# A change to a kernel

A Trainium2 kernel in Tile. Each change is traced through the code before it is run; then its result is given, and at the end why.

## The inputs

From the reference program:

~~~python
D_MODEL = 1024
BATCH = 1
SEQ = 256
DEPTH = 2
DEC_BATCH = 1
DEC_SEQ = 32
PAST_LEN = 512
CHUNK = 64
N_MIXERS = 2
N_A_LAYERS = (DEPTH + 1) // 2
N_B_LAYERS = DEPTH // 2
LRU_WIDTH = D_MODEL
LRU_HEADS = 8
LRU_BLOCK = LRU_WIDTH // LRU_HEADS
LRU_CONV_WIDTH = 4
LRU_C = 8.0
CF_CONV_WIDTH = 31
PEER_HEADS = 8
PEER_NKEYS = 128
PEER_NEXPERTS = PEER_NKEYS * PEER_NKEYS
PEER_DK = 256
PEER_TOPK = 16
PEER_BLOCK = 256
EPS = 1e-6
kernel_name = "hybrid_rglru_conformer_peer_stream"
_first_inputs = setup_inputs
_narrow_inputs = setup_inputs
~~~

The reference program's inputs, by name, type and shape:

~~~text
x_prompt: float32 [1, 256, 1024]
x_sample: float32 [1, 32, 1024]
c_prompt: float32 [1, 1024]
c_sample: float32 [1, 1024]
state_lru_h: float32 [1, 1, 1024]
state_lru_conv: float32 [1, 1, 3, 1024]
state_dwconv: float32 [1, 1, 30, 1024]
ada_w: float32 [2, 1024, 6144]
ada_b: float32 [2, 6144]
norm_mix: float32 [2, 1024]
norm_ffn: float32 [2, 1024]
norm_final: float32 [1024]
lru_w_in: float32 [1, 1024, 2048]
lru_b_in: float32 [1, 2048]
lru_conv_w: float32 [1, 4, 1024]
lru_conv_b: float32 [1, 1024]
lru_gate_a_w: float32 [1, 8, 128, 128]
lru_gate_a_b: float32 [1, 1024]
lru_gate_x_w: float32 [1, 8, 128, 128]
lru_gate_x_b: float32 [1, 1024]
lru_lambda: float32 [1, 1024]
lru_w_out: float32 [1, 1024, 1024]
lru_b_out: float32 [1, 1024]
cf_w_pw1: float32 [1, 1024, 2048]
cf_b_pw1: float32 [1, 2048]
cf_dw_w: float32 [1, 31, 1024]
cf_dw_b: float32 [1, 1024]
cf_ln_g: float32 [1, 1024]
cf_ln_b: float32 [1, 1024]
cf_w_pw2: float32 [1, 1024, 1024]
cf_b_pw2: float32 [1, 1024]
peer_w_q: float32 [2, 1024, 2048]
peer_k1: float32 [2, 128, 128]
peer_k2: float32 [2, 128, 128]
peer_u: float32 [2, 16384, 1024]
peer_v: float32 [2, 16384, 1024]
~~~

## The kernel

This version passes the check below. Parts that the changes do not touch are left out, as marked.

~~~python
import math
from contextlib import ExitStack
import concourse.bass as bass
import concourse.tile as tile
from concourse import mybir
from concourse.masks import make_identity
from concourse._compat import with_exitstack
F32 = mybir.dt.float32
F32R = mybir.dt.float32r
I32 = mybir.dt.int32
U32 = mybir.dt.uint32
AF = mybir.ActivationFunctionType
# ... lines 13 to 16 left out
P = 128
# ... lines 18 to 22 left out
NE = 16384
# ... lines 24 to 26 left out
ET = NE // P
# ... lines 28 to 34 left out
BIG = ET * NP
NB = 2
@with_exitstack
def trunk_kernel(ctx: ExitStack, tc: tile.TileContext, I: dict, O: list):
# ... lines 39 to 41 left out
    const = ctx.enter_context(tc.tile_pool(name="const", bufs=1))
    bigp = ctx.enter_context(tc.tile_pool(name="bigp", bufs=1))
    strm = ctx.enter_context(tc.tile_pool(name="strm", bufs=2))
    work = ctx.enter_context(tc.tile_pool(name="work", bufs=2))
    psA = ctx.enter_context(tc.tile_pool(name="psA", bufs=4, space=PSUM))
    psB = ctx.enter_context(tc.tile_pool(name="psB", bufs=4, space=PSUM))
    drp = ctx.enter_context(tc.tile_pool(name="drp", bufs=1, space=DRAM))
# ... lines 49 to 69 left out
    iota = const.tile([P, P], F32, name="iota")
    G.iota(iota, [[1, P]], base=0, channel_multiplier=0, allow_small_or_imprecise_dtypes=True)
    offs = const.tile([P, TOPK], F32, name="offs")
    for i in range(TOPK):
        G.memset(offs[:, i:i + 1], float(OFF[i]))
    dmask = const.tile([P, 32], F32, name="dmask")
    V.tensor_tensor(dmask, ident[:, 0:32], ident[:, 32:64], op=ALU.add)
    V.tensor_tensor(dmask, dmask, ident[:, 64:96], op=ALU.add)
    V.tensor_tensor(dmask, dmask, ident[:, 96:128], op=ALU.add)
    vec_items = []
    vcol = {}
    def vec(name, ap, rows):
        vcol[name] = sum(r for _, _, r in vec_items)
        vec_items.append((name, ap, rows))
    def flat(name):
        ap = I[name]
        return ap.rearrange(" ".join("abcdef"[:len(ap.shape)]) + " -> (" + " ".join("abcdef"[:len(ap.shape)]) + ")")
    def fvec(name, lo=0, n=None, key=None):
        ap = flat(name)
        n = ap.shape[0] if n is None else n
        vec(key or name, ap[lo:lo + n].rearrange("(r p) -> r p", p=P), n // P)
    fvec("c_prompt")
    fvec("c_sample")
    fvec("norm_mix")
    fvec("ada_b")
    for n in ("lru_b_in", "lru_conv_w", "lru_conv_b", "lru_gate_a_b", "lru_gate_x_b", "lru_lambda", "lru_b_out",
              "state_lru_h", "state_lru_conv", "norm_ffn", "norm_final", "cf_b_pw1", "cf_dw_b", "cf_ln_g", "cf_ln_b",
              "cf_b_pw2"):
        fvec(n)
    nrows = sum(r for _, _, r in vec_items)
    nvt = -(-nrows // P)
    vecT = const.tile([P, nvt * P], F32, name="vecT")
    vec_rows = {}
    def load_vec(b, eng):
        rt = vec_rows[b] = scr[:, 2048 + b * P:2048 + (b + 1) * P]
        if nrows < (b + 1) * P:
            V.memset(rt, 0.0)
        r0 = 0
        for name, ap, rows in vec_items:
            lo, hi = max(r0, b * P), min(r0 + rows, (b + 1) * P)
            if lo < hi:
                eng.dma_start(rt[lo - b * P:hi - b * P], ap[lo - r0:hi - r0])
            r0 += rows
    def finish_vec(b):
        pt = bank()
        TE.transpose(pt[:, :P], vec_rows[b], ident)
        V.tensor_copy(vecT[:, b * P:(b + 1) * P], pt[:, :P])
    def vc(name, j=0, n=1):
        return vecT[:, vcol[name] + j:vcol[name] + j + n]
    GRP = ((0, 0, NP), (1, NP, T))
    def v8(off, w=T):
# ... lines 121 to 131 stand in the diff
            self.ops, self.pos, self.last, self.step, self.group = ops, 0, None, -1, group
    items = []
    threads = []
    budget = {"V": 0.0, "S": 0.0, "G": 0.0}
    CAP = {"V": 2.6, "S": 2.6, "G": 2.0}
    rate = {"next": 0}
    def run_threads(n):
        started = {}
        for th in list(threads):
            if th.group is not None:
                k = started.get(th.group[0], 0)
                if k >= th.group[1]:
                    continue
                started[th.group[0]] = k + 1
            while th.pos < len(th.ops):
                op = th.ops[th.pos]
                eng, cost, fn = op[:3]
                if eng == "R":
                    if n < rate["next"]:
                        break
                    rate["next"] = max(rate["next"], n) + cost
                    th.pos += 1
                    continue
                if eng == "C":
                    if not fn():
                        break
                    th.pos += 1
                    continue
                hop = op[3] if len(op) > 3 else (0 if eng == th.last or th.last is None else 1)
                if n < th.step + hop:
                    break
                if eng in budget:
                    if budget[eng] < min(cost, CAP[eng]):
                        break
                    budget[eng] -= cost
                else:
                    for e in budget:
                        budget[e] += cost
                fn()
                th.last, th.step = eng, n
                th.pos += 1
            if th.pos == len(th.ops):
                threads.remove(th)
                if th.group is not None:
                    started[th.group[0]] -= 1
    def drain_threads():
        while threads:
            for e in budget:
                budget[e] = 1e9
            run_threads(drain_threads.n)
            drain_threads.n += 8
        for e in budget:
            budget[e] = 0.0
        rate["next"] = 0
    drain_threads.n = 1 << 30
    def run_stream():
        N = len(items)
        rings, first = {}, {}
        for k, main in enumerate(items):
# ... lines 191 to 199 stand in the diff
            it = items[k]
            f = getattr(it, what)
            if f is not None:
# ... lines 203 to 225 stand in the diff
            if not 0 <= n < N:
                continue
            stage(n, "pe")
            it = items[n]
            for e, u in zip("VSG", it.use):
                budget[e] = min(CAP[e], budget[e] + it.tpe + sum(x.tpe for x in it.extra) - u)
# ... lines 232 to 238 stand in the diff
    def mm3(ps, w, a, n):
        k = 0
        for wi, ais in ((0, (0, 1)), (1, (0,))):
            for c in range(C):
                for ai in ais:
# ... lines 244 to 256 stand in the diff
                    nc.sync.dma_start(r3[32 * q:32 * q + 32],
                                      col[q * 256:(q + 1) * 256].rearrange("(b d) f -> d b f", d=32))
            else:
                nc.sync.dma_start(r3, col.rearrange("(c p) f -> p c f", p=P))
        def split():
            st["w"] = split_w(st["raw"], pool)
# ... lines 263 to 270 stand in the diff
    ring_pos = {}
    def ada_unit(l, u, ring, pre=None, now=False):
        st = {}
        out = []
        for k in range(C):
            pos = ring_pos[ring[0]] = ring_pos.get(ring[0], -1) + 1
            def load(k=k, pos=pos):
                st[k] = bview(ring[1] + pos % ring[2] * 1024, 1024)
                nc.sync.dma_start(st[k], I["ada_w"][l, k * P:(k + 1) * P, u * D:(u + 1) * D])
            def pe(k=k):
                if k == 0:
                    st["ps"] = bank(True)
                for j in range(2):
                    g = k % 2 * 2 + j
                    TE.matmul(st["ps"][32 * g:32 * g + 32, :], scT[:, k, :], st[k][:, j * 512:(j + 1) * 512],
                              start=(k < 2), stop=(k >= C - 2))
            out.append(Item(load, pe, tpe=0.5, ring=(ring[0], ring[2]), pre=pre if k == 0 else None))
        def tr(m):
            def f():
                TE.transpose(st["ps"][:, m * P:(m + 1) * P], st["row", m % 2], ident)
            return f
        def cp(m):
            def f():
                row = st["row", m % 2] = work.tile([P, P], F32, tag="vrow", name="arow")
                S.copy(row, st["ps"][:, m * P:(m + 1) * P])
            return f
        def fin():
            src = st["ps"].rearrange("p (m r h w) -> p r h m w", m=4, r=2, h=2)
            b = vc("ada_b", l * 48 + u * 8, 8).rearrange("p (h m) -> p h m", h=2)
            for g in range(2):
                dst = adaT[l][:, g, u * 8:(u + 1) * 8].rearrange("p (h m) -> p h m", h=2)
                V.tensor_tensor(dst, src[:, 0, :, :, g], b, op=ALU.add)
                V.tensor_tensor(dst, src[:, 1, :, :, g], dst, op=ALU.add)
        def post():
            if now:
                for m in range(4):
                    cp(m)()
                    tr(m)()
                fin()
            else:
                threads.append(Thread([("S", 0.2, cp(0)), ("S", 0.2, cp(1)), ("P", 0.15, tr(0)), ("P", 0.15, tr(1)),
                                       ("S", 0.2, cp(2)), ("S", 0.2, cp(3)), ("P", 0.15, tr(2)), ("P", 0.15, tr(3)),
                                       ("V", 0.4, fin)]))
        out[-1].post = post
        return out
    def ada(l, g, which, c):
        return adaT[l][:, g, which * 8 + c:which * 8 + c + 1]
    def ada8(l, g, which):
        return adaT[l][:, g, which * 8:which * 8 + 8]
    def sq_mm(ps, src8, sq8, c):
        S.activation(sq8[:, c, :], src8[:, c, :], AF.Square)
# ... lines 322 to 330 left out
        ps = bank()
# ... lines 332 to 335 left out
    def mod_scale(l, gname, sc):
        for g, lo, hi in GRP:
            V.scalar_tensor_tensor(modA[:, g], ada8(l, g, sc), 1.0, vc(gname, l * C, C), op0=ALU.add, op1=ALU.mult)
    def sample_mod(l, x8, r, out8, sh, lo=NP):
        bc = [P, C, NS]
        o = out8[:, :, lo:lo + NS]
# ... lines 342 to 344 left out
    def split_hi(src8, c, lo=0, hi=T):
        S.copy(rnd8[0][:, c, lo:hi], src8[:, c, lo:hi])
    def split_lo(src8, c, lo=0, hi=T):
        V.tensor_tensor(rnd8[1][:, c, lo:hi], src8[:, c, lo:hi], rnd8[0][:, c, lo:hi].bitcast(F32), op=ALU.subtract)
# ... lines 349 to 361 left out
    def to_blocks(fn, dst8, src8, c, lo, hi):
        q, bh = c // 2, c % 2
        for b4 in range(4):
            i0 = slice(32 * b4, 32 * b4 + 32)
            fn(dst8[32 * q:32 * q + 32, 4 * bh + b4, lo:hi], src8[i0, c, lo:hi], b4, i0)
    shp = const.tile([P, 2, C], F32, name="shp")
    def residual(l, x8, tmp8, xm8, ps, c, which, bname, stat):
        for g, lo, hi in GRP:
            V.tensor_scalar(tmp8[:, c, lo:hi], ps[:, lo:hi], vc(bname, c), ada(l, g, which, c),
# ... lines 371 to 406 left out
    eidx = work.tile([P, NS], U32, name="eidx", bufs=1)
    gsel = work.tile([P, NS], F32, name="gsel", bufs=1)
    zs = work.tile([P, NS], F32, name="zs", bufs=1)
    smx = work.tile([P, 2 * HEADS + 2], F32, name="smx", bufs=1)
    gz = big.rearrange("p (i t) -> p i t", t=NP)
    HK = HEADS * TOPK
    def peer_items(l, st, x8, sq8, hT8, hp8, rep8, ada_list):
# ... lines 414 to 417 left out
        def keys():
            kr = [scr[:, 3072 + i * P:3072 + (i + 1) * P] for i in range(2)]
            pt = {}
            def load():
                for i, n in enumerate(("peer_k1", "peer_k2")):
                    nc.sync.dma_start(kr[i], I[n][l])
# ... lines 424 to 427 left out
            return Thread([("D", 0, load), ("P", 0.2, tr, 4),
                           ("V", 0.3, lambda: V.tensor_copy(kT.rearrange("p n k -> p (n k)"), pt[0][:, :2 * P]))])
        st["keys"] = keys
        def begin():
# ... lines 432 to 436 left out
            def lo(b):
# ... lines 438 to 443 left out
            staggered((0, scale), (1, hi), (2, lo))
# ... lines 445 to 486 left out
        def wq_post(h, half):
            def post(ps):
                k = 2 * h + half
                q = scr[:, 1152 + half * T:1152 + (half + 1) * T]
                sc = scr[:, 1728 + half * 256:1728 + half * 256 + 256].rearrange("p (a k) -> p a k", a=2)
                S.copy(q, ps[:, :T])
                def scores():
                    pt = st["sc", k] = bank()
                    for tt in range(2):
                        TE.matmul(pt[:, tt * P:(tt + 1) * P], q[:, tt * P:(tt + 1) * P], kT[:, half],
                                  start=True, stop=True)
                    if k == 0:
                        st["ss"] = bank(True)
                    j = h // 2
                    o = (half * 2 + h % 2) * P
                    TE.matmul(st["ss"][32 * j:32 * j + 32, o:o + P], q[:, NP:T], kT[:, half], start=True, stop=True)
                def ev():
                    S.copy(sc.rearrange("p a k -> p (a k)"), st.pop(("sc", k))[:, :2 * P])
                def top():
                    top16(*[(vals[half][:, tt * HEADS + h], idxs[half][:, tt * HEADS + h], sc[:, tt])
                            for tt in range(2)])
                ops = [("P", 0.7, scores), ("S", 0.35, ev), ("V", 1.4, top)]
                if k == 15:
                    ops += [("S", 0.5, lambda: S.copy(ssc.rearrange("p i h k -> p (i h k)"), st.pop("ss")))]
                    for i in range(2):
                        ops.append(("V", 1.4, lambda i=i: top16(
                            *[(vals[i][:, 2 * HEADS + hl], idxs[i][:, 2 * HEADS + hl], ssc[:, i, hl])
                              for hl in range(2)])))
                    ops.append(("V", 0, start_select))
                threads.append(Thread(ops))
            return post
        def select_ops():
# ... lines 519 to 608 left out
            def ev(tt):
                def f():
                    pt = st.pop(("slot", tt))
# ... lines 612 to 624 left out
        def gate_ops(g):
# ... lines 626 to 650 left out
            def ev():
# ... lines 652 to 656 left out
                if nz < ET:
# ... lines 658 to 671 left out
        def z_item(i):
            s = {}
            def load():
                s["raw"] = raw_tile()
                r3 = s["raw"].rearrange("p (e d) -> p e d", e=4)
                rows = U[l, i * P:(i + 1) * P]
                for q in range(4):
                    nc.sync.dma_start(r3[32 * q:32 * q + 32],
                                      rows[:, q * 256:(q + 1) * 256].rearrange("(eb ee) d -> ee eb d", eb=4))
            def prep():
                s["ut"] = strm.tile([P, 1024], F32, tag="ut", name="ut", bufs=2)
                V.transpose(s["ut"].rearrange("p (b e n) -> p e b n", b=8, e=4),
                            s["raw"].rearrange("p (e b n) -> p e b n", e=4, b=8))
            def split():
                pool_lo = lo_on_pool(i)
                it.use = (1.5, 1.3, 2.4) if pool_lo else (2.6, 1.3, 0)
                s["w"] = split_w(s["ut"], pool_lo)
# ... lines 689 to 692 left out
            def post():
                ps = st["zb"].rearrange("p (i t) -> p i t", i=2)
                nt = st["nt"]
                dst = gz[:, i - 1:i + 1, :]
                if nt < NP:
                    S.activation(dst[:, :, nt:], ps[:, :, nt:], AF.Gelu_apprx_tanh)
                if nt:
                    S.activation(ps[:, :, :nt], ps[:, :, :nt], AF.Gelu_apprx_tanh)
                    V.tensor_tensor(dst[:, :, :nt], ps[:, :, :nt], dst[:, :, :nt], op=ALU.mult)
                st["nz"] = i + 1
            it = Item(load, pe, prep=prep, split=split, post=post if i % 2 else None, tpe=2.9)
            return it
        hs_v = scr[:, 2 * D:3 * D]
        lz = scr[:, 2 * D:3 * D].rearrange("p (s t) -> p s t", s=NS)
        fin = {}
        def s_up(s):
            gt = scr[:, (s % 2) * D:(s % 2 + 1) * D]
            def ga():
                if s == 0:
                    nc.sync.dma_start(hs_v, hsave)
                G.indirect_dma_start(out=gt, out_offset=None, in_=Uf,
                                     in_offset=bass.IndirectOffsetOnAxis(ap=eidx[:, s:s + 1], axis=0))
            def dot():
                V.scalar_tensor_tensor(gt, gt, 1.0, hs_v, op0=ALU.mult, op1=ALU.mult, accum_out=zs[:, s:s + 1])
            ops = [("R", 1.6, None), ("G", 0.1, ga), ("V", 1.3, dot, 2)]
            if s == NS - 1:
                def act():
                    S.activation(zs, zs, AF.Gelu_apprx_tanh)
                def mid():
                    V.tensor_tensor(zs, zs, gsel, op=ALU.mult)
                    V.tensor_tensor(lz, dmask.unsqueeze(1).to_broadcast([P, NS, NS]),
                                    zs.unsqueeze(2).to_broadcast([P, NS, NS]), op=ALU.mult)
                    for j in range(NS):
                        threads.append(Thread(s_down(j), group=("down%d" % l, 2)))
                ops += [("S", 0.2, act, 2), ("V", 1.4, mid, 2)]
            return ops
        def s_down(s):
            gt = scr[:, (s % 2) * D:(s % 2 + 1) * D]
            def ga():
                G.indirect_dma_start(out=gt, out_offset=None, in_=Vf,
                                     in_offset=bass.IndirectOffsetOnAxis(ap=eidx[:, s:s + 1], axis=0))
            def mm():
                if s == 0:
                    st["sps"] = bank()
                for half in range(2):
                    g = 2 * (s % 2) + half
                    TE.matmul(st["sps"][32 * g:32 * g + 32, :], lz[:, s], gt[:, half * 512:(half + 1) * 512],
                              start=(s < 2), stop=(s >= NS - 2))
            ops = [("R", 1.6, None), ("G", 0.1, ga), ("P", 0.9, mm, 3)]
            if s == NS - 1:
                ops += fin["sample"]
            return ops
        acc = [[None, None], [None, None]]
        wsp = {}
# ... lines 747 to 753 stand in the diff
                    assert st["nt"] == NP
                if i % 2 == 0 and i:
                    split_gz()
                s["w"] = split_w(s["raw"])
            def split_gz():
                o = (i // 2 % 4) * 2 * NP
                w = wsp[i // 2] = [r[:, o:o + 2 * NP] for r in rnd]
                src = gz[:, i:i + 2, :].rearrange("p i t -> p (i t)")
                S.copy(w[0], src)
                V.tensor_tensor(w[1], src, w[0].bitcast(F32), op=ALU.subtract)
            def pe():
                if i == 0:
                    for tt in range(2):
                        for half in range(2):
                            acc[tt][half] = bank(True)
                w = wsp[i // 2]
                order = [(b, aa, tt) for b, aa in ((0, (0, 1)), (1, (0,))) for tt in range(2)]
                if i == ET - 1:
                    order.sort(key=lambda o: o[2])
                for b, aa, tt in order:
                    if True:
                        c0 = (i % 2) * NP + tt * P
                        for a in aa:
# ... lines 777 to 783 stand in the diff
            z = z_item(i)
            if i == 0:
                z.pre = begin
            out.append(z)
            if 1 <= i <= HEADS:
                for half in range(2):
                    out.append(dense_item(I["peer_w_q"][l], 2 * i - 2 + half, wq_post(i - 1, half), perm=True,
                                          pool=True))
            elif i:
# ... lines 793 to 800 stand in the diff
        sq, r = scr[:, 0:C * NS].rearrange("p (c t) -> p c t", c=C), scr[:, C * NS:(C + 1) * NS]
        def ev():
            S.copy(tm, st["sps"])
        def tr():
            s["pt"] = bank()
            for c in range(4):
                TE.transpose(s["pt"][:, c * P:(c + 1) * P], tm[:, c * P:(c + 1) * P], ident)
        def up():
            red = scr[:, 3328:3328 + 256].rearrange("p (c h t) -> p c h t", c=4, h=2)
            src = s["pt"].rearrange("p (c b h t) -> p c b h t", c=4, b=2, h=2)
            V.tensor_copy(red, src[:, :, 0])
            V.tensor_tensor(red, red, src[:, :, 1], op=ALU.add)
            for k in range(C):
                V.scalar_tensor_tensor(x8[:, k, NP:T], red[:, k % 4, k // 4], ada(l, 1, 5, k), x8[:, k, NP:T],
                                       op0=ALU.mult, op1=ALU.add)
        def mm():
            s["ps"] = bank()
            for c in range(C):
                TE.matmul(s["ps"][:, :NS], ones, sq[:, c, :], start=(c == 0), stop=(c == C - 1))
        return [("S", 0.5, ev), ("P", 0.6, tr), ("V", 1.5, up),
                ("S", 0.4, lambda: S.activation(sq, x8[:, :, NP:T], AF.Square)), ("P", 0.6, mm),
                ("S", 0.3, lambda: S.activation(r, s["ps"][:, :NS], AF.Sqrt, bias=eps)),
                ("V", 0.3, lambda: V.reciprocal(r, r)), ("X", 0, lambda: done(r), 0)]
    tst = const.tile([P, 8], F32, name="tst")
    def rows_of(col8, dst, o=512):
        s = {}
        def diag(h):
            def f():
                s["d"] = scr[:, o:o + 512]
                for c in range(4):
                    V.tensor_scalar(s["d"][:, c * P:(c + 1) * P], ident, col8[:, 4 * h + c:4 * h + c + 1], None,
                                    op0=ALU.mult)
            return f
        def mm(h):
            def f():
                s["ps"] = bank()
                TE.matmul(s["ps"], ones, s["d"], start=True, stop=True)
            return f
        def ev(h):
            return lambda: S.activation(dst[:, h * 512:(h + 1) * 512], s["ps"], AF.Copy, scale=float(D))
        return [op for h in range(2) for op in (("V", 0.9, diag(h)), ("P", 0.9, mm(h)), ("S", 0.5, ev(h)))]
    def token_rows(x8, xt):
        s = {}
        def tr(tt, h):
            def f():
                s["ps"] = bank()
                for c in range(4):
                    TE.transpose(s["ps"][:, c * P:(c + 1) * P], x8[:, 4 * h + c, tt * P:(tt + 1) * P], ident)
            return f
        def ev(tt, h):
            return lambda: S.copy(xt[:, tt, h * 512:(h + 1) * 512], s["ps"])
# ... lines 852 to 866 left out
    def with_ada(its, units):
        for k, it in enumerate(its):
            n = 2 if 3 <= k < 10 else 1
            it.extra = units[:n]
            del units[:n]
        for it in its[2 * C:]:
            it.post_first = True
# ... lines 874 to 945 left out
    def rec_post(c):
        def post(ps):
            S.activation(XP[:, c, PO:PO + NP], ps[:, :NP], AF.Identity, bias=vc("lru_b_in", C + c))
            S.activation(XP[:, c, SO:SO + NS], ps[:, NP:T], AF.Identity, bias=vc("lru_b_in", C + c))
            def conv():
                for lo, hi, o0 in ((0, NP, PO), (NP, T, SO)):
                    n = hi - lo
                    V.tensor_scalar(XC[:, c, lo:hi], XP[:, c, o0 - 3:o0 - 3 + n], vc("lru_conv_w", c),
                                    vc("lru_conv_b", c), op0=ALU.mult, op1=ALU.add)
                    for k in range(1, 4):
                        V.scalar_tensor_tensor(XC[:, c, lo:hi], XP[:, c, o0 - 3 + k:o0 - 3 + k + n],
                                               vc("lru_conv_w", k * C + c), XC[:, c, lo:hi], op0=ALU.mult, op1=ALU.add)
            s = {}
            def gates():
                for n in range(2):
                    s[n] = bank()
                    TE.matmul(s[n][:, :T], GW[:, n, c], XC[:, c, :], start=True, stop=True)
            def sig():
                for n, dst, b in ((0, RA, "lru_gate_a_b"), (1, IB, "lru_gate_x_b")):
                    S.activation(dst[:, c, :], s[n][:, :T], AF.Sigmoid, bias=vc(b, c))
                S.activation(ML[:, c, :], RA[:, c, :], AF.Tanh, scale=sp[:, 4, c:c + 1])
            def ib():
                G.tensor_tensor(IB[:, c, :], IB[:, c, :], XC[:, c, :], op=ALU.mult)
                if c == C - 1:
                    lru_tail()
            threads.append(Thread([("V", 1.8, conv), ("P", 1.0, gates), ("S", 1.2, sig), ("G", 0.9, ib)]))
        return post
# ... lines 973 to 986 left out
            V.tensor_tensor_scan(ML[:, c, NP:T], RA[:, c, NP:T], IB[:, c, NP:T], vc("state_lru_h", c),
                                 ALU.mult, ALU.add)
        vops = [("V", 0.75, lambda c=c: v1(c), 0) for c in range(C)]
        sops = [("S", 0.33, lambda c=c: ex(c), 0) for c in range(C)]
        for c in range(C):
            sops += [("C", 0, lambda c=c: n["v1"] >= min(C, c // 4 * 4 + 4)), ("S", 0.33, lambda c=c: sq(c), 0)]
            vops += [("C", 0, lambda c=c: n["sq"] > c), ("V", 0.95, lambda c=c: v2(c), 0)]
        threads.append(Thread(sops))
        threads.append(Thread(vops))
    def gate_post(c):
        def post(ps):
            S.activation(GATE[:, c, :], ps[:, :T], AF.Identity, bias=vc("lru_b_in", c))
        return post
    def pre_wout():
        drain_threads()
        mod_scale(0, "norm_ffn", 4)
        threads.append(stp0["keys"]())
        staggered((0, lambda c: S.activation(GATE[:, c, :], GATE[:, c, :], AF.Gelu_apprx_tanh)),
                  (0, lambda c: V.tensor_tensor(hT8[:, c, :], ML[:, c, :], GATE[:, c, :], op=ALU.mult)),
                  (1, lambda c: split_hi(hT8, c)), (2, lambda c: split_lo(hT8, c)))
    def state0():
        so = scr[:, 3400:3464]
        V.tensor_copy(so[:, 0:8], ML[:, :, NP - 1])
        V.tensor_copy(so[:, 8:16], ML[:, :, T - 1])
        V.tensor_copy(so[:, 16:40].rearrange("p (k c) -> p c k", k=3), XP[:, :, PO + NP - 3:PO + NP])
        V.tensor_copy(so[:, 40:64].rearrange("p (k c) -> p c k", k=3), XP[:, :, SO + NS - 3:SO + NS])
        rows_out(so, 64, [(0, 8, rp(h_p)), (8, 16, rp(h_s)), (16, 40, rp(cv_p)), (40, 64, rp(cv_s))])
    y_p, y_s, h_p, cv_p, dw_p, h_s, cv_s, dw_s = O
    def rp(ap):
        d = " ".join("abcd"[:len(ap.shape)])
        return ap.rearrange(d + " -> (" + d + ")").rearrange("(r p) -> r p", p=P)
    load_vec(0, nc.scalar)
    finish_vec(0)
    x_in()
    def pre_ada0():
        start0()
    stp0, stp1 = {}, {}
    ra, rb, rc = ("ada0", 11056, 6), ("ada1", 0, 4), ("ada2", 60 * NP, 6)
    a00 = ada_unit(0, 0, ra, pre=pre_ada0, now=True) + ada_unit(0, 1, ra, now=True)
    a00[6].pre = x_T
    a00[12].pre = lru_consts
    items += a00
    a01 = [it for u in (2, 4, 3) for it in ada_unit(0, u, rb)]
    d = []
    for c in range(C):
        d.append(dense_item(w_in, C + c, rec_post(c),
                            pre=(lambda: norm0(hT8)) if c == 0 else None))
    for c in range(C):
        d.append(dense_item(w_in, c, gate_post(c)))
    for c in range(C):
        d.append(dense_item(w_out, c, (lambda c: lambda ps: residual(0, x8, sq8, hp8, ps, c, 2, "lru_b_out", stp0))(c),
# ... lines 1038 to 1043 stand in the diff
    pre_b = it0[0].pre
    def pre_peer0():
        drain_threads()
        pre_b()
    it0[0].pre = pre_peer0
    BY_V, BY_SHIFT = (0, 1, 2, 7), (3, 4, 5, 6)
    o = 0
    DWW = bview(o, 4 * 1024).rearrange("p (c q j m) -> p c q j m", c=4, q=4, j=8); o += 4096
    SW = 30 + NP + 30 + NS
    GLU = v8(o, SW); o += C * SW
    x8b = v8(o); o += C * T
    tms = bview(o, 512); o += 512
    TMB = bview(o, 2 * D).rearrange("p (a d) -> p a d", a=2)
    RTS = bview(o, 5 * P)
    SH = bview(o, 16 * SW).rearrange("p (c q t) -> p c q t", c=4, q=4); o += 16 * SW
    XTO = o
    XTB = bview(o, 2 * D).rearrange("p (a d) -> p a d", a=2); o += 2 * D
    G2R = bview(o, D); o += D
    hs8 = v8(o, NS); o += C * NS
    rd = ("ada3", o, 4); o += 4096
    assert o <= HP
    D8 = v8(XT0)
    DPO, DSO = 30, 30 + NP + 30
    OW = SW - 30
    wv = scr[:, 3072:3072 + 2 * P].rearrange("p (b r) -> p b r", b=2)
    TAPS = scr[:, 3584:3584 + 4 * CW]
    CA = [scr[:, 640 + i * 320:640 + i * 320 + OW] for i in range(2)]
    CG, CT = scr[:, 3072:3072 + OW], [bview(XTO + i * 320, OW) for i in range(9)]
    CM, CD, CV = (scr[:, 1536 + (i + 1) * T:1536 + (i + 2) * T] for i in range(3))
    dw = I["cf_dw_w"][0]
    def tap(c, k):
        i = k * 3 + c if c < 3 else 3 * CW + k
        return TAPS[:, i:i + 1]
    def conv_loads():
        V.memset(RTS[:, :2 * P], 0.0)
        for b in range(2):
            for sh in range(4):
                n = 8 if sh < 3 else 7
                nc.sync.dma_start(RTS[:16 * n, b * P + 32 * sh:b * P + 32 * sh + 32],
                                  dw[sh::4, b * 512:(b + 1) * 512].rearrange("j (r m) -> j r m", m=32))
        nc.sync.dma_start(RTS[:3 * CW, 2 * P:3 * P], dw[:, :3 * P].rearrange("k (c p) -> k c p", p=P))
        nc.sync.dma_start(RTS[3 * CW:4 * CW, 2 * P:3 * P], dw[:, 7 * P:])
        for b in range(2):
            nc.sync.dma_start(RTS[:120, (3 + b) * P:(4 + b) * P],
                              I["state_dwconv"][0, 0, 15 * b:15 * b + 15].rearrange("k (c p) -> (k c) p", p=P))
    def conv_consts():
        ops = []
        s = {}
        def tr():
            s["pt"], s["pu"] = bank(), bank()
# ... lines 1094 to 1114 left out
    vs = len(it0) - ET
# ... lines 1116 to 1121 left out
    def at_v(its, i, fn):
        it = its[len(its) - ET + i]
        it.pre = chain(it.pre, fn)
# ... lines 1125 to 1169 left out
    def gt_post(c):
        def post(ps):
            S.activation(scr[:, (c % 2) * T:(c % 2 + 1) * T], ps[:, :T], AF.Sigmoid, bias=vc("cf_b_pw1", C + c))
        return post
    def val_post(c):
        def post(ps):
            sg = scr[:, (c % 2) * T:(c % 2 + 1) * T]
            V.scalar_tensor_tensor(GLU[:, c, DPO:DPO + NP], ps[:, :NP], vc("cf_b_pw1", c), sg[:, :NP],
                                   op0=ALU.add, op1=ALU.mult)
            V.scalar_tensor_tensor(GLU[:, c, DSO:DSO + NS], ps[:, NP:T], vc("cf_b_pw1", c), sg[:, NP:T],
                                   op0=ALU.add, op1=ALU.mult)
            if c in BY_V:
                conv_vector(c)
            elif c % 2 == 0:
                conv_shift(c - 1)
        return post
    def conv_vector(c):
        last = c == C - 1
        own = 21 if last else CW
        def some(k0, k1):
            def f():
# ... lines 1191 to 1198 left out
                if k1 == own:
# ... lines 1200 to 1202 left out
                    for lo, hi, o0 in ((0, NP, 0), (NP, T, DSO - 30)):
                        V.tensor_tensor(D8[:, c, lo:hi], CA[0][:, o0:o0 + hi - lo], CA[1][:, o0:o0 + hi - lo],
# ... lines 1205 to 1219 left out
        threads.append(Thread(ops, group=("conv", 1)))
# ... lines 1221 to 1249 left out
            n = len(done)
            def mean():
                if n == 1:
                    st1["m4"] = bank(True)
                TE.matmul(st1["m4"][:, :T], ones, D8[:, c, :], start=(n == 1), stop=(n == 4))
            ops = [("P", 0.3, mean)]
            if n == 4:
                ops.append(("S", 0.4, lambda: S.activation(CM, st1["m4"][:, :T], AF.Copy, scale=2.0)))
                ops.append(("X", 0, lambda: [moments(k) for k in done[:4]], 0))
                st1["m"] = True
            threads.append(Thread(ops))
        else:
            moments(c)
    def moments(c):
        def sub():
            V.tensor_tensor(D8[:, c, :], D8[:, c, :], CM, op=ALU.subtract)
        def sq():
            S.activation(sq8[:, c, :], D8[:, c, :], AF.Square)
        def mm():
            n = st1["n"] = st1.get("n", 0) + 1
            if n == 1:
                st1["s1"], st1["s2"] = bank(True), bank(True)
            TE.matmul(st1["s1"][:, :T], ones, D8[:, c, :], start=(n == 1), stop=(n == C))
            TE.matmul(st1["s2"][:, :T], ones, sq8[:, c, :], start=(n == 1), stop=(n == C))
        threads.append(Thread([("V", 0.4, sub), ("S", 0.4, sq), ("P", 0.5, mm)]))
    def pre_pw2():
        drain_threads()
        assert st1["n"] == C
        mod_scale(1, "norm_ffn", 4)
        threads.append(Thread([("P", 0, state1, 3)]))
        threads.append(stp1["keys"]())
        r = scr[:, 1536:1536 + T]
        S.copy(CD, st1["s1"][:, :T])
        S.activation(CV, st1["s1"][:, :T], AF.Square)
        V.tensor_tensor(CV, st1["s2"][:, :T], CV, op=ALU.subtract)
        S.activation(r, CV, AF.Sqrt, bias=eps)
        for c in range(C):
            (V, G)[c % 2].tensor_tensor(D8[:, c, :], D8[:, c, :], CD, op=ALU.subtract)
        V.reciprocal(r, r)
        staggered((0, lambda c: V.tensor_tensor(D8[:, c, :], D8[:, c, :], r, op=ALU.mult)),
                  (1, lambda c: S.activation(hT8[:, c, :], D8[:, c, :], AF.Silu, bias=vc("cf_ln_b", c),
                                             scale=vc("cf_ln_g", c))),
                  (2, lambda c: split_hi(hT8, c)), (3, lambda c: split_lo(hT8, c)))
    a2 = [it for u in (2, 4, 3) for it in ada_unit(1, u, rd)]
    d = []
    for n, c in enumerate((0, 1, 3, 4, 2, 5, 6, 7)):
        d.append(dense_item(I["cf_w_pw1"][0], C + c, gt_post(c), pre=pre_pw1 if n == 0 else None, pool=True))
        d.append(dense_item(I["cf_w_pw1"][0], c, val_post(c), pool=True))
    for c in range(C):
        d.append(dense_item(I["cf_w_pw2"][0], c,
# ... lines 1300 to 1305 stand in the diff
            for b in range(2):
                so = scr[:, 3400:3520]
                V.tensor_copy(so.rearrange("p (k c) -> p c k", c=C), GLU[:, :, o0 + 15 * b:o0 + 15 * b + 15])
                rows_out(so, 120, [(0, 120, dst[0, 0, 15 * b:15 * b + 15].rearrange("k (c p) -> (k c) p", p=P))])
    it1, acc1, fin1 = peer_items(1, stp1, x8b, sq8, hT8, hp8, rep8, ada_unit(1, 5, ("ada4", 60 * NP, 6)))
    pre_c = it1[0].pre
    def pre_peer1():
        drain_threads()
        pre_c()
    it1[0].pre = pre_peer1
    o = 0
    x8c = v8(o); o += C * T
    XTC = bview(o, 2 * D).rearrange("p (a d) -> p a d", a=2); o += 2 * D
    TMC = bview(o, 2 * D).rearrange("p (a d) -> p a d", a=2); o += 2 * D
    G2C = bview(o, D); o += D
    NFR = bview(o, D); o += D
    tmc = bview(o, 512); o += 512
    ys8 = v8(o, NS); o += C * NS
    yo = bview(o, D); o += D
    def side1(r):
        def norm():
            bc = [P, C, NS]
            V.tensor_tensor(ys8, x8c[:, :, NP:T], r.unsqueeze(1).to_broadcast(bc), op=ALU.mult)
            V.tensor_tensor(ys8, ys8, vc("norm_final", 0, C).unsqueeze(2).to_broadcast(bc), op=ALU.mult)
        s = {}
        ops = [("V", 0.9, norm)]
        for h in range(2):
            def tr(h=h):
                s["ps"] = bank()
                for c in range(4):
                    TE.transpose(s["ps"][:NS, c * P:(c + 1) * P], ys8[:, 4 * h + c, :], ident)
            def ev(h=h):
                S.copy(yo[:NS, h * 512:(h + 1) * 512], s["ps"][:NS])
                if h:
                    nc.sync.dma_start(y_s[0], yo[:NS])
            ops += [("P", 0.5, tr), ("S", 0.5, ev)]
        threads.append(Thread(rows_of(ada8(1, 0, 5), G2C) + token_rows(x8c, XTC)))
        threads.append(Thread(ops + rows_of(vc("norm_final", 0, C), NFR, 1024)))
    fin1["sample"] = sample_out(1, stp1, x8c, tmc, side1)
    at_v(it1, 64, lambda: x_back(x8c))
    items += it1
    run_stream()
    drain_threads()
    rs = prompt_out(acc1, XTC, TMC, G2C)
    for tt, hs in HALF:
        V.scalar_tensor_tensor(TMC[:, tt, hs], XTC[:, tt, hs], rs[:, tt:tt + 1], NFR[:, hs], op0=ALU.mult, op1=ALU.mult)
        nc.sync.dma_start(y_p[0, tt * P:(tt + 1) * P, hs], TMC[:, tt, hs])
_INS = ['x_prompt', 'x_sample', 'c_prompt', 'c_sample', 'state_lru_h', 'state_lru_conv', 'state_dwconv', 'ada_w', 'ada_b',
        'norm_mix', 'norm_ffn', 'norm_final', 'lru_w_in', 'lru_b_in', 'lru_conv_w', 'lru_conv_b', 'lru_gate_a_w',
        'lru_gate_a_b', 'lru_gate_x_w', 'lru_gate_x_b', 'lru_lambda', 'lru_w_out', 'lru_b_out', 'cf_w_pw1', 'cf_b_pw1',
        'cf_dw_w', 'cf_dw_b', 'cf_ln_g', 'cf_ln_b', 'cf_w_pw2', 'cf_b_pw2', 'peer_w_q', 'peer_k1', 'peer_k2', 'peer_u',
# ... lines 1357 to 1378 left out
~~~

## The check

Each version is built for the chip and then run in the instruction-level simulator with its race detector on. The run must end, and the outputs must be finite and agree with the reference within bounds. A version can fail by a data race, a semaphore race, a deadlock, NaN or inf, wrong values, a read of memory that it has not written, or a refusal by the build. The simulator fills memory that was never written with NaN and refuses most reads of bytes that still belong to an earlier tile. Tile gives a tile its slot at its first write; tiles of one tag take their slots in the order in which the code first writes them, while other ready work may be reordered; a deadlock over slots is found when the kernel is built. The race detector takes semaphore waits and drains, with what follows from them, as order. Queue order serves between TensorE's matmuls and transposes, except in the row-tile case below; on another engine it does not order a compute instruction's write after an earlier compute instruction's read, whatever the distance. It also counts as data races, when nothing orders them, two engines on one PSUM bank and 32-partition quadrant, reads included; two matmuls from different row tiles of one tiling mode into one bank and quadrant; and two Pool instructions in which different Q7 cores both read or both write the same 16 partitions, the cores being counted from each operand's start partition. A wait on an engine's compute instruction covers its earlier compute instructions. Most reads of SBUF or PSUM bytes last written under another tensor's name are refused, padding included.

## Change 1, to the kernel above

~~~diff
--- before.py
+++ after.py
@@ -121,11 +121,12 @@
         return bview(off, C * w).rearrange("p (c t) -> p c t", c=C)
     class Item:
         def __init__(self, load, pe, prep=None, split=None, post=None, pre=None, tpe=2.9, use=(0, 0, 0),
-                     ring=("raw", 3)):
+                     ring=("raw", 2)):
             self.load, self.pe, self.prep, self.split, self.post, self.pre = load, pe, prep, split, post, pre
             self.tpe, self.use = tpe, use
             self.ring = ring
             self.extra = []
+            self.free = False
             self.post_first = False
     class Thread:
         def __init__(self, ops, group=None):
@@ -191,9 +192,16 @@
             for it in [main] + main.extra:
                 rings.setdefault(it.ring, []).append(it)
                 first.setdefault(it.ring, k)
+        held = {r: [] for r in rings}
         def load_next(ring):
             if rings[ring]:
-                rings[ring].pop(0).load()
+                held[ring].append(rings[ring].pop(0))
+                held[ring][-1].load()
+        def free(it):
+            it.free = True
+            while held[it.ring] and held[it.ring][0].free:
+                held[it.ring].pop(0)
+                load_next(it.ring)
         def stage(k, what):
             if not 0 <= k < N:
                 return
@@ -203,23 +211,23 @@
                 f()
             last = "prep" if it.prep is not None else "split" if it.split is not None else "pe"
             if what == last:
-                load_next(it.ring)
+                free(it)
             for e in it.extra:
                 f = getattr(e, what)
                 if f is not None:
                     f()
                 if what == "pe":
-                    load_next(e.ring)
-        for n in range(-4, N + 1):
+                    free(e)
+        for n in range(-5, N + 1):
             for r, k in first.items():
-                if n == max(k - 6, -4):
+                if n == max(k - 6, -5):
                     for _ in range(r[1]):
                         load_next(r)
             early = 0 <= n - 1 < N and items[n - 1].post_first
             if early:
                 stage(n - 1, "post")
-            stage(n + 2, "prep")
-            stage(n + 1, "split")
+            stage(n + 3, "prep")
+            stage(n + 2, "split")
             if not early:
                 stage(n - 1, "post")
             stage(n, "pre")
@@ -232,7 +240,7 @@
             run_threads(n)
     def split_w(src, pool_lo=False):
         hi = strm.tile([P, 1024], F32R, tag="hi", name="hi", bufs=3)
-        lo = strm.tile([P, 1024], F32R, tag="lo", name="lo", bufs=2)
+        lo = strm.tile([P, 1024], F32R, tag="lo", name="lo", bufs=3)
         S.copy(hi, src)
         (G if pool_lo else V).tensor_tensor(lo, src, hi.bitcast(F32), op=ALU.subtract)
         return hi, lo
@@ -244,13 +252,16 @@
                     TE.matmul(ps, w[wi][:, c * P:(c + 1) * P], a[ai][:, c, :n], start=(k == 0), stop=(k == 3 * C - 1))
                     k += 1
     rnd8 = [r.rearrange("p (c t) -> p c t", c=C) for r in rnd]
-    def raw_tile():
-        return strm.tile([P, 1024], F32, tag="raw", name="raw", bufs=3)
+    def raw_tile(it=None):
+        return strm.tile([P, 1024], F32, tag=it.ring[0] if it else "raw", name="raw", bufs=2)
+    def alternate(its):
+        for it in its[1::2]:
+            it.ring = ("ut", 2)
     def dense_item(w_ap, fc, post, pre=None, perm=False, pool=False):
         st = {}
         col = w_ap[:, fc * P:(fc + 1) * P]
         def load():
-            st["raw"] = raw_tile()
+            st["raw"] = raw_tile(st["it"])
             r3 = st["raw"].rearrange("p (c f) -> p c f", c=C)
             if perm:
                 for q in range(4):
@@ -263,8 +274,9 @@
         def pe():
             st["ps"] = bank()
             mm3(st["ps"][:, :T], st["w"], rnd8, T)
-        return Item(load, pe, split=split, post=lambda: post(st["ps"]), pre=pre, tpe=3.2,
-                    use=(0, 1.3, 2.4) if pool else (1.2, 1.3, 0))
+        it = st["it"] = Item(load, pe, split=split, post=lambda: post(st["ps"]), pre=pre, tpe=3.2,
+                             use=(0, 1.3, 2.4) if pool else (1.2, 1.3, 0))
+        return it
     scT = const.tile([P, C, 32], F32, name="scT")
     V.memset(scT, 0.0)
     adaT = [const.tile([P, 2, 48], F32, name=f"adaT{l}") for l in range(2)]
@@ -747,7 +759,7 @@
         def v_item(i):
             s = {}
             def load():
-                s["raw"] = raw_tile()
+                s["raw"] = raw_tile(s["it"])
                 nc.sync.dma_start(s["raw"], VV[l, i * P:(i + 1) * P])
             def split():
                 if i == 0:
@@ -777,7 +789,8 @@
                             for half in range(2):
                                 TE.matmul(acc[tt][half], w[a][:, c0:c0 + P], s["w"][b][:, half * 512:(half + 1) * 512],
                                           start=(i == 0 and a == 0 and b == 0), stop=(i == ET - 1 and b == 1))
-            return Item(load, pe, split=split, pre=split_gz if i == 0 else None, tpe=2.72, use=(1.5, 1.3, 0))
+            it = s["it"] = Item(load, pe, split=split, pre=split_gz if i == 0 else None, tpe=2.72, use=(1.5, 1.3, 0))
+            return it
         out = []
         ada_list = list(ada_list)
         for i in range(ET):
@@ -793,8 +806,9 @@
                 z.extra = ada_list[:1 + i % 2]
                 del ada_list[:1 + i % 2]
         assert not ada_list
-        for i in range(ET):
-            out.append(v_item(i))
+        vs = [v_item(i) for i in range(ET)]
+        alternate(vs[8:])
+        out += vs
         return out, acc, fin
     def sample_out(l, st, x8, tm, done):
         s = {}
@@ -1038,6 +1052,7 @@
                             pre=pre_wout if c == 0 else None))
     d[2 * C + 1].pre = state0
     with_ada(d, a01)
+    alternate(d[:16])
     items += d
     a1 = ada_unit(0, 5, rc) + [it for u in range(2) for it in ada_unit(1, u, rc)]
     it0, acc0, fin0 = peer_items(0, stp0, x8, sq8, hT8, hp8, rep8, a1)
@@ -1300,6 +1315,7 @@
                             (lambda c: lambda ps: residual(1, x8b, sq8, hp8, ps, c, 2, "cf_b_pw2", stp1))(c),
                             pre=pre_pw2 if c == 0 else None))
     with_ada(d, a2)
+    alternate(d[:16])
     items += d
     def state1():
         for o0, dst in ((DPO + NP - 30, dw_p), (DSO + NS - 30, dw_s)):
~~~

### Trace

**Step 1. Hunks in order.**
- `Item`: the default ring goes from `("raw", 3)` to `("raw", 2)`, and a `free` flag is added.
- `run_stream`: `held` lists and `free(it)` replace the direct `load_next(it.ring)`. The loop starts at -5, prep moves to `n + 3` and split to `n + 2`.
- `split_w`: tag `lo` goes from 2 to 3 bufs.
- `raw_tile(it)`: the tag is `it.ring[0]`, bufs 2. `alternate` puts every second item on ring `("ut", 2)`.
- `dense_item` and `v_item`: they pass their item to `raw_tile`.
- `peer_items`: `alternate(vs[8:])`. Both dense lists: `alternate(d[:16])`.
- Touched: strm tags `raw`, `ut`, `hi`, `lo`. No PSUM bank and no explicit semaphore changes.

**Step 2. Space and operands.** Each of these tiles is 1024 fp32, 4096 bytes per partition. `raw` loses one (-4096) and `lo` gains one (+4096). `ut` keeps bufs 2 and the same size. Net change is 0 bytes. The dtype under tag `ut` is F32 from both users. Every engine operand keeps its form: a DMA into SBUF, `S.copy` and a subtract. Nothing illegal appears here.

**Step 3. Is `st["it"]` set before `load` reads it?** `load` runs only from `load_next` inside `run_stream`, after all items are built; `it = st["it"] = Item(...)` has run by then. `z_item` still calls `raw_tile()` with no argument, giving tag `raw`, and its item has the default ring `("raw", 2)`, which agree. Closed.

**Step 4. Does `free` keep the order of loads?** A z item frees at prep (`n + 3`), a dense item at split (`n + 2`). With z_2 after two dense items, z_2 can free before the dense item in front of it. `while held[it.ring] and held[it.ring][0].free` pops only from the head, so a load replaces the oldest freed tile only after the items before it have been read. For the `raw` tag alone, loads are emitted after the reads that release their slot. Ada extras free at `what == "pe"` on their own rings, in order. Closed for `raw`.

**Step 5. Lookahead in `hi`/`lo`.** At trip n, the split of item n+2 is emitted before the pe of item n. Items n, n+1 and n+2 then hold three `hi` and three `lo` tiles; bufs are 3 for each. The slot for n+2 comes from item n-1, whose matmuls were emitted on the previous trip. Closed by `bufs=3` on both.

**Step 6. `split_gz` one trip earlier.** v_item 0 runs its `split_gz` in `pre`; for even i > 0 it runs in split, now two items ahead. `o = (i // 2 % 4) * 2 * NP` cycles four regions of `rnd`, so pair p reuses the region of pair p-4, long finished. It reads `gz[:, i:i + 2]`, written by z posts that all precede, except near the start: the split of v_2 falls at n = index(v_0), after all z posts through z_127 (post at `n - 1`; whether the split comes first matters only for late gz columns, and it reads columns 2 and 3). Closed.

**Step 7. Who shares tag `ut`, and in what order are its tiles first written?** Writers:
- `z_item.prep`: `s["ut"] = strm.tile([P, 1024], F32, tag="ut", name="ut", bufs=2)`, then `V.transpose(s["ut"]...)`. This is outside the ring accounting.
- Ring `("ut", 2)` loads: d[1], d[3], ..., d[15] of layer 0, then vs[9], vs[11], ..., vs[127] of layer 0, then the layer 1 items.

`rings.setdefault(it.ring, []).append(it)` builds a single list for the whole stream, since the printed code calls `run_stream()` once, after `items += it1`. Question: do ring loads run ahead across the z phase?

**Step 8. Run the `ut` ring by hand.** Start: `for _ in range(r[1])` loads d[1] and d[3]; both slots are taken. At the split of d[1], `free` pops it and loads d[5]. The split of d[3] loads d[7], and so on. The split of d[11] loads d[15]. The split of d[13] then calls `load_next`, and the next list entry is vs[9] of layer 0. The split of d[15] loads vs[11]. No condition in `load_next` tests how far ahead the item stands; `if rings[ring]:` is all.

So vs[9] and vs[11] have their DMA loads emitted when n + 2 is the index of d[13] and d[15]. Layer 0's d has 24 items, so z_0 sits at d index 24, and its prep is emitted at the trip where n + 3 = 24, n = 21 relative to d. The load of vs[11] came at n = 13. Code order of first writes on `ut` is therefore: ..., d[13], d[15], vs[9], vs[11], z_0's `ut`, z_1's `ut`, ...

**Step 9. Slots.** vs[9] takes d[13]'s slot and vs[11] takes d[15]'s; both `ut` slots now hold V rows. They are released only after the last reads, in `s["w"] = split_w(s["raw"])` of v_item 9 and 11: `S.copy(hi, src)` and the subtract. z_0's `V.transpose(s["ut"]...)` is the third and needs the slot of vs[9].

**Step 10. Can the split of vs[9] go first by reordering?** It writes a `hi` tile, and tag `hi` is first written in code order. z_0's `hi` comes before vs[9]'s, and z_0's `S.copy(hi, src)` reads z_0's `ut`. Chain: z_0 `ut` waits for vs[9] raw's release; that waits for vs[9]'s `S.copy` into its `hi`; that `hi` comes after z_0's `hi`; which reads z_0's `ut`. This is a cycle. Three `hi` buffers do not help: z_0's `hi` is first written before vs[9]'s whatever their number; 128 z items and 16 dense items lie between.

**Step 11. Could something shield it?** `pre_peer0` only calls `drain_threads()` and `pre_b`; neither touches rings. The `ring` of z items is not what decides; their `ut` tile is taken regardless. In the old code vs items loaded under `raw`, and only z items used `ut`, so no such crossing existed. Layer 1 would meet the same crossing with its own vs[9], vs[11], but layer 0 comes first. Left-out lines lie in other functions; the deciding lines are all printed.

**Step 12. Forecast.** The tile-slot cycle over `ut` holds on every schedule and should be met when the kernel is built, before any simulation. Space, operand, `hi`/`lo` and `raw` order checks found nothing earlier. The expected outcome is a deadlock.

Verdict before the run: it deadlocks (chance of passing: 4 in 100).

### Result

The version deadlocked.

~~~text
DeadlockException: Deadlock detected!
Tile raw_1492 (needed by I-1493, InstDMACopy from kernel.py::691) is waiting for a slot of tag 'raw' (without tag= or offset=, a tile's tag is its name) of pool 'strm' (bufs=2); all of that tag's slots are held by raw_1390, raw_1438.
Tile ut_1486 (needed by I-1487, InstStreamTranspose from kernel.py::695) is waiting for a slot of tag 'ut' (without tag= or offset=, a tile's tag is its name) of pool 'strm' (bufs=2); all of that tag's slots are held by raw_1063, raw_974.
If the tiles on a line above must be live at the same time, raise bufs= for their tag or give some of them another tag.
  line 1391, in kernel: with _tile.TileContext(nc) as tc:
~~~

## Trying a fix

Steps 8 to 10 found this fault. I-1487 is z_0's `V.transpose`; its ut_1486 finds both `ut` slots held by raw_1063 and raw_974, the early vs[9] and vs[11] loads. The raw_1492 wait behind it follows. A repair can end each `ut` ring with its phase.

~~~diff
--- before.py
+++ after.py
@@ -257,5 +257,5 @@
     def alternate(its):
         for it in its[1::2]:
-            it.ring = ("ut", 2)
+            it.ring = ("ut", 2, its[1])
     def dense_item(w_ap, fc, post, pre=None, perm=False, pool=False):
         st = {}
~~~

Each `alternate` call now makes its own ring, still with tag `ut` and two loads. vs[9] and vs[11] load at the trip of vs[3], after every z split. No space is added. The new risk is layer 1's d[1] and d[3], loaded at the trip of vs[123] before vs[125] and vs[127] are split; those splits need no later `ut` load, so no cycle is expected. A hidden fault in the longer lookahead remains possible, though passing is likely. Chance of passing: 86 in 100.

The patched version passed the check.

The run confirms that no slot deadlock is left and that the longer lookahead and the `free` order pass the check. The patched version was not run on a chip. The patch cures the fault for the check and keeps every part of the change. It gives up only the `ut` loads that the last splits of one phase triggered for the next; layer 1's d[1] and d[3] are still loaded before layer 0's V items end. The message names the holders as raw tiles but does not say which items they belong to; that they are vs[9] and vs[11] comes from the count in step 8. Passing a separate key at each `alternate` call would serve as well.

## Why change 1 failed

The deciding rule, that tiles of one tag are first written in code order, comes from the check's text; the message confirms that raw tiles held the `ut` slots. Before change 1, V rows were loaded under `raw` and among the printed lines only z items used `ut`, so no load could take a z item's slot ahead of it.

On a chip. The build stops while the instructions are being ordered, so no program exists and nothing reaches a chip.

The trace in hindsight. Steps 7 to 10 decided it.

Step 6, "after all z posts through z_127", is false: with no `post_first`, `stage(n + 2, "split")` precedes `stage(n - 1, "post")`, so v_2's split comes before z_127's post. Its close still holds, since it reads columns 2 and 3.

Step 10, "128 z items and 16 dense items lie between", is miscounted: between z_0 and v_9 lie 127 z, 16 dense and 9 v items.

Step 11, "Left-out lines lie in other functions", is false: `z_item` itself has lines left out between `split` and `post`, though the cycle does not rest on them.

The patched version showed no second fault.

To carry over. When streamed items are moved onto a tag that other code also allocates, run the prefetch list past the end of each phase and check whether it claims the slots for a later phase before the tiles that must come first.
